# A change to a kernel

A Trainium2 kernel in raw Bass. Each change is traced through the code before it is run; then its result is given, and at the end why.

## The inputs

From the reference program:

~~~python
D_MODEL = 1024
BATCH = 1
SEQ = 1024
DEPTH = 1
GRID_W = 64
CTX_LEN = 256
N_MIXERS = 3
MIX_SHORTCONV = 0
MIX_HYENA = 1
MIX_ATTN = 2
CONV_W = 3
EPS = 1e-6
HY_ORDER = 2
HY_EMB = 33
HY_BANDS = (HY_EMB - 1) // 2
HY_FILTER_HIDDEN = 64
HY_FAST_DECAY = 0.3
HY_SLOW_DECAY = 1.5
HY_TARGET = 1e-2
HEAD_DIM = 128
N_Q_HEADS = D_MODEL // HEAD_DIM
N_KV_HEADS = 2
Q_PER_KV = N_Q_HEADS // N_KV_HEADS
AXIS_DIM = HEAD_DIM // 2
ROPE_THETA = 10000.0
Q_BLOCK = 128
N_EXPERTS = 16
EC_CAPACITY_FACTOR = 2
D_EXPERT = D_MODEL
CHUNK = 64
D_MLSTM = D_MODEL // 2
D_POOL = D_MODEL - D_MLSTM
N_HEADS = 4
HEAD_DIM_2 = D_MLSTM // N_HEADS
CONV_WIDTH = 4
POOL_WINDOWS = (2, 4, 8, 16)
N_POOL_GROUPS = len(POOL_WINDOWS)
POOL_GROUP_DIM = D_POOL // N_POOL_GROUPS
N_EXPERT_GROUPS = 4
EXPERTS_PER_GROUP = 8
N_EXPERTS_2 = N_EXPERT_GROUPS * EXPERTS_PER_GROUP
TOP_K = 2
D_EXPERT_2 = D_MODEL // 2
MOE_BLOCK = 128
COL_U = 0
COL_V = COL_U + D_MLSTM
COL_O = COL_V + D_MLSTM
def setup_inputs(seed=0):
    out = dict(first_inputs(seed))
    for name, value in second_inputs(seed + 1).items():
        if name != "x":
            out[name + "_2"] = value
    return out
def setup_inputs(seed=0):
    import zlib
    import numpy as np
    out = dict(_drawn_inputs(seed))
    spreads = {}
    factors = {'conv_b_2': 2.721,
     'b_igate_2': 64.0,
     'mlstm_norm_g_2': 4.834,
     'b_pool_2': 2.708,
     'b_router_group_2': 12.265,
     'b_router_expert_2': 4.507,
     'final_g_2': 7.713}
    for name, (base, spread) in spreads.items():
        noise = np.random.default_rng([zlib.crc32(name.encode()), seed]).standard_normal(out[name].shape)
        drawn = base * np.exp(spread * noise) if base else spread * noise
        out[name] = jnp.asarray(drawn.astype(out[name].dtype))
    for name, factor in factors.items():
        out[name] = (out[name] * factor).astype(out[name].dtype)
    return out
~~~

## The kernel

This version passes the check below. Parts that the changes do not touch are left out, as marked.

~~~python
from contextlib import ExitStack
import concourse.bass as bass
from concourse import mybir
from concourse.alu_op_type import AluOpType as ALU
F32 = mybir.dt.float32
F32R = mybir.dt.float32r
U32 = mybir.dt.uint32
ACT = mybir.ActivationFunctionType
AX = mybir.AxisListType.X
P = 128
D = 1024
T = 1024
NT = T // P
KD = D // P
# ... lines 15 to 26 left out
SEMS = """
    h2_done x1_done var2 rstd2 h2_out y_ready zs_hi tr2 h2T_ready sq2 zs_lo
    rt_done wait_passed ada_done split_done z_done y_half x1_half sq_half z_rest hy_rest z_early z_early_lo og_rest m1_lo hy_done pool_out m2_y final_done consts
    masks var_ready rstd_ready stored m1_tok m1_y_done rows_zero rows_in small_in
    silu_ready half_sum sq_done mod_ready tr_ready tr_hi split_hi f_part cv_done c_copied route1 e1_exp m1_used m1_hi
    m1_xT m1_xT_hi slots_ready m1_silu m1_hT m1_hT_hi if_zero gate_in if_hi v_even gate_exp branch d2_out uc_ready
    q_mm pm_ready pv hn_tr num_out final_in dve_steps cols_tr mod_mm xn_done
    tr_lo sums_out sums2_out sums_in row_cols row_tr row_copied rows_out rows_here c_here mid_tr tr_mid v_mm pool_steps neg_out mb_in mask_done exp_done small_ready small_exp sq_out intra_out kt_mm kw_out st_mm c_ready hd_out cell_w ov_l last_y last_out m2_row m2_dst rows_known aff_ready halves_out affT_tr m1_xT_lo m1_hid m1_hT_lo if_lo v_odd if_mm pool_mm k_mm k_out s_mm
    hn_ready q_out
"""
class Steps:
    def __init__(self, eng, sem):
        self.eng, self.sem, self.n, self.extra = eng, sem, 0, 0
    def mark(self, ins):
        ins.then_inc(self.sem, 1)
        self.n += 1
    def wait(self):
        self.eng.wait_ge(self.sem, self.extra + self.n)
def in_pairs(eng, count, body, steps=None, per=0):
# ... lines 46 to 59 left out
        steps.extra, steps.n = 0, at + per * turns
# ... lines 61 to 65 left out
def build(nc, ctx, io, out):
    def sb(name, shape, dt=F32, scope=ctx):
        return scope.enter_context(nc.sbuf_tensor(name, shape, dt))
# ... lines 69 to 84 left out
    gain = sb("gain", [P, 4, 8])
# ... lines 86 to 99 left out
    xz = sb("xz", [P, KD, T])
    ps = ctx.enter_context(nc.psum_tensor("ps", [P, 8, 512], F32))
# ... lines 102 to 111 left out
    vtmp = sb("vtmp", [P, 2, 512], scope=mixer)
# ... lines 113 to 221 left out
    S = {}
    for name in SEMS.split():
        S[name] = ctx.enter_context(nc.semaphore(name))
# ... lines 225 to 269 left out
    lines += [[(name, 2 * KD), (name + "_2", 2 * KD)] for name in ("tr_ready", "tr_hi", "tr_lo")]
# ... lines 271 to 275 left out
            past[name], done = done, done + count
    def sems(name, n):
        return [ctx.enter_context(nc.semaphore(f"{name}{s}")) for s in range(n)]
    ring_in = sems("ring_in", RING)
    x_in = sems("x_in", NT)
    xs_in, y_added = sems("xs_in", 2), sems("y_added", 2)
    m2_out = y_added
    xt_in, x1_out = sems("xt_in", 2), sems("x1_out", 2)
    XT_PAST = {"": 0, "_2": 16 * NT // 2}
    XS_PAST = 16 * E1 // 2
    block = ctx.enter_context(nc.Block())
    A, B = 0, 1
    SUMS = [[(B, 0, k) for k in range(8)] + [(B, 1, k) for k in range(2)],
            [(B, 1, k) for k in range(2, 8)] + [(B, 2, k) for k in range(4)],
            [(A, 2, k) for k in range(8)] + [(B, 2, k) for k in range(4, 8)],
            [(A, 3, k) for k in range(8)] + [(B, 3, k) for k in range(4)],
            [(A, 4, k) for k in range(8)] + [(B, 3, k) for k in range(4, 8)],
            [(A, 5, k) for k in range(8)] + [(B, 4, k) for k in range(4)],
            [(B, 4, k) for k in range(4, 8)] + [(B, 5, k) for k in range(8)],
            []]
    SUM_AT = [2 * KD + sum(len(SUMS[g]) for g in range(f)) for f in range(KD)]
    def summed(b, part):
        return next(SUM_AT[f] + i + 1 for f in range(KD) for i, at in enumerate(SUMS[f]) if at == (b, part, 7))
    def in_acc2(b, part):
        return b == B and part in (0, 2, 3, 4)
    SPLITS1, ADAS1 = 3 * KD + KD, 2 * KD + 4 * KD + 6 * KD
    used1 = [-(-(SPLITS1 - s) // SPLIT_RING) for s in range(SPLIT_RING)]
    used1 += [-(-(ADAS1 - s) // ADA_RING) for s in range(ADA_RING)] + [0] * (RING - SPLIT_RING - ADA_RING)
    def split_landed(eng, q, m):
        eng.wait_ge(ring_in[m % SPLIT_RING], 16 * (q + m // SPLIT_RING + 1))
    def ada_landed(eng, q, a):
        eng.wait_ge(ring_in[SPLIT_RING + a % ADA_RING], 16 * (q + a // ADA_RING + 1))
    def m1_landed(eng, e, c):
        eng.wait_ge(ring_in[c % RING], 16 * (used1[c % RING] + 2 * e + c // RING + 1))
    def settle(eng):
        eng.sem_inc(S["wait_passed"])
    def in_line(v):
        return v.rearrange("p t e -> p (t e)")
    def by_tile(v):
        return in_line(v).rearrange("p (e t) -> p t e", t=NT)
    def static(q):
# ... lines 317 to 322 stand in the diff
    w_out1 = io["sc_w_out"].rearrange("(k p) n -> p k n", p=P)
    ada1 = io["ada_w"].rearrange("(k p) n -> p k n", p=P)
    ada2 = io["ada_w_2"].rearrange("(k p) n -> p k n", p=P)
    moe_g, moe_u, moe_d = (io[n].rearrange("e (k p) n -> e p k n", p=P)
                           for n in ("moe_w_gate", "moe_w_up", "moe_w_down"))
    x_tiles = io["x"].rearrange("(t p) d -> p t d", p=P)
    x1_tiles = x1_dram.rearrange("(t p) d -> p t d", p=P)
    h2_tiles = h2_dram.rearrange("(t p) d -> p t d", p=P)
    w_in2, w_out2 = (io[n].rearrange("(k p) n -> p k n", p=P) for n in ("w_in_2", "w_out_2"))
    m2_g, m2_u = (io[n].rearrange("e (p k) n -> e p (k n)", p=P) for n in ("w_expert_gate_2", "w_expert_up_2"))
    m2_d = io["w_expert_down_2"].rearrange("e (k p) n -> e p k n", p=P)
    x3_tiles = x3_dram.rearrange("(t p) d -> p t d", p=P)
    h4_tiles = h4_dram.rearrange("(t p) d -> p t d", p=P)
    LAST_Z = {"": KD - 1, "_2": 3}
    FIRST_O, FIRST_P = 2 * F2, 3 * F2 + 8
    WINDOWS = (2, 4, 8, 16)
    D2_RING = 4
    def d2_at(m):
        return (m % D2_RING, m // D2_RING) if m < 20 else (m - 16, 0)
    d2_uses = [sum(d2_at(m)[0] == s for m in range(24)) for s in range(RING)]
    used2 = [u + 2 * E1 + d2_uses[s] for s, u in enumerate(used1)]
    def m2_at(q, r, c):
        if static(q):
            s = 2 * q + r
            n = c if s == 0 else 12 * s - 4 + c - (8 if s == E2 else 0)
            return n, n % RING, n % WSETS, n // RING
        n = 12 * r - 4 + c
        return 24 * q + n, n % RING, n % WSETS, 2 * q + n // RING
    def y_bank(q, e):
        return 0 if static(q) and e == E2 - 2 else 4
    def m2_steps(eng, body):
        for r in range(2):
            body(0, r)
        with eng.Fori(1, E2 // 2 - 1) as q:
            for r in range(2):
                body(q, r)
        for s in range(E2 - 2, E2 + 1):
            body(s // 2, s % 2)
    def overflow_blocks(eng, overflow):
        eng.wait_ge(S["ov_known"], 1 + past["ov_known"])
        blocks = eng.value_load(bexp_u[0:1, 0, NBLK:NBLK + 1], min_val=0, max_val=NOVF)
# ... lines 364 to 367 left out
        return blocks
    one_rows = [ring[:, 2 * t, :] for t in range(6)] + [xz[:, 6, :], sg]
    two_rows = [ring[:, 2 * t + 1, :] for t in range(6)] + [xz[:, 7, :], hid]
    x_rows = [(mH, mL)[t // WSETS][:, t % WSETS, :].bitcast(F32) for t in range(NT)]
    row_at = [{}, {}]
    at = [0, 0]
    for b, name, n in ((0, "c", 8), (0, "c_2", 8), (0, "ada_b", 48), (0, "norm_g", 16), (0, "norm1_g_2", 8),
                       (0, "norm2_g_2", 8), (0, "sc_conv", 24), (1, "ada_b_2", 48), (1, "conv_w_2", 16),
                       (1, "conv_b_2", 4), (1, "mlstm_norm_g_2", 4), (1, "mlstm_skip_2", 4), (1, "b_pool_2", 4),
                       (1, "pool_scale_2", 4), (1, "final_g_2", 8)):
        row_at[b][name] = (at[b], n)
        at[b] += n
    def col(name, j, n=1):
        b = 0 if name in row_at[0] else 1
        return cols[:, b, bass.ds(row_at[b][name][0] + j, n)]
    @block.sync
    def _(sp):
        def ada_chunk(src, q, a, k, j, first=False):
            if not first:
                sp.wait_ge(S["ada_done"], 4 * q + a - ADA_RING + 1)
                if not static(q):
                    settle(sp)
            sp.dma_start(ring[:, SPLIT_RING + a % ADA_RING, :],
                         src[:, k, bass.ds(D * j, D)]).then_inc(ring_in[SPLIT_RING + a % ADA_RING], 16)
        def split_chunk(src, q, m, n, first=False):
            if not first:
                sp.wait_ge(S["split_done"], 6 * q + m - SPLIT_RING + 1)
                if not static(q):
                    settle(sp)
            slot = ring[:, m % SPLIT_RING, :]
            sp.dma_start(slot.rearrange("p (k n) -> p k n", n=n) if n < D else slot,
                         src).then_inc(ring_in[m % SPLIT_RING], 16)
        def in_chunks(q, r):
            for p, part in enumerate((1, 2, 0)):
                split_chunk(w_in1[:, :, bass.ds((2 * q + r) * P + part * D, P)], q, 3 * r + p, P,
                            first=static(q) and q == 0)
        for a in range(ADA_RING):
            ada_chunk(ada1, 0, a, a % KD, a // KD, first=True)
        for a in range(ADA_RING, 12):
            ada_chunk(ada1, 0, a, a % KD, a // KD)
# ... lines 408 to 413 stand in the diff
            if f < KD - 1:
                in_chunks((f + 1) // 2, (f + 1) % 2)
            for i, (b, part, k) in enumerate(SUMS[f]):
                ada_chunk((ada1, ada2)[b], 0, SUM_AT[f] + i, k, part)
        for k in range(KD):
            split_chunk(w_out1[:, k, :], 4, k, D)
        def output_stage(b, residual):
            def o_step(q, r):
                s = 2 * q + r
                if not (static(q) and s == NT):
                    if not (static(q) and s < 2):
                        sp.wait_ge(x1_out[r], 16 * q + XT_PAST[b])
                        if not static(q):
                            settle(sp)
                        sp.wait_ge(S["h2_done" + b], s - 1 + past["h2_done" + b])
                        if not static(q):
                            settle(sp)
                    sp.dma_start(xt[:, r, :], residual[:, s, :]).then_inc(xt_in[r], 16)
            in_pairs(sp, NT + 1, o_step)
        sp.wait_ge(S["z_done"], KD)
        output_stage("", x_tiles)
        def m1_step(q, r):
            e = 2 * q + r
            for c in range(24):
                s = c % RING
                if static(q) and e == 0 and c < RING:
                    if s < SPLIT_RING:
                        sp.wait_ge(S["split_done"], s + 1 + SPLIT_RING * (used1[s] - 1))
                    elif s < SPLIT_RING + ADA_RING:
                        sp.wait_ge(S["ada_done"], s - SPLIT_RING + 1 + ADA_RING * (used1[s] - 1))
                else:
                    sp.wait_ge(S["m1_lo"], 24 * e + c - RING + 1)
                    if not static(q):
                        settle(sp)
                if c < 16:
                    n, kp = c // 8, (c % 8) // 2
                    src = (moe_g, moe_u)[c % 2][e, :, 2 * kp:2 * kp + 2, 512 * n:512 * n + 512]
                    dst = ring[:, s, :].rearrange("p (k n) -> p k n", k=2)
                else:
                    src, dst = moe_d[e, :, c - 16, :], ring[:, s, :]
# ... lines 454 to 518 left out
        for t in range(NT):
            sp.dma_start(x_rows[t], x3_tiles[:, t, :]).then_inc(x_in[t], 16)
        for t in range(NT):
            sp.wait_ge(S["final_done"], t + 1)
            sp.dma_start(out.rearrange("(t p) d -> p t d", p=P)[:, t, :], one_rows[t]).then_inc(x_in[t], 16)
        for t in range(NT):
            sp.wait_ge(x_in[t], 64)
    @block.gpsimd
    def _(pool):
# ... lines 528 to 554 left out
        for half in range(2):
# ... lines 556 to 558 left out
        for part in range(6):
            pool.wait_ge(S["ada_done"], summed(B, part))
# ... lines 561 to 630 left out
        for half in range(2):
# ... lines 632 to 640 left out
        steps = Steps(pool, S["pool_steps"])
        def step(ins):
            steps.mark(ins)
# ... lines 644 to 657 left out
        def pool_sums(g):
# ... lines 659 to 661 left out
            while span < WINDOWS[g]:
                to = tB[:] if span in (1, 4) else dst
                steps.mark(pool.tensor_copy(to[:, 0:span], src[:, 0:span]))
# ... lines 665 to 778 left out
            pool.wait_ge(m2_out[0], 16 * b + 16 * (E2 // 2) + XS_PAST)
            settle(pool)
            pool.wait_ge(S["m2_lo"], 12 * b + 12 * E2 + 11 + past["m2_lo"])
            settle(pool)
            pool.tensor_copy(tok_out[0][:], row_of[:, bass.ds(b + (E2 - 1), 1)]).then_inc(S["m2_row"], 1)
            gate_rows(gated, ys[1], slice(0, D))
            pool.wait_ge(S["m2_row"], 2 * b + 3 * (E2 - 1) + 2)
            settle(pool)
            scatter_rows(gated, tok_out[0]).then_inc(m2_out[0], 16)
        blocks = overflow_blocks(pool, overflow)
        pool.wait_ge(m2_out[1], 16 * (E2 // 2 - 1) + XS_PAST)
        pool.wait_ge(m2_out[0], 16 * blocks + 16 * (E2 // 2) + XS_PAST)
        settle(pool)
        pool.tensor_copy(last_tok[:], row_of[:, bass.ds(blocks + (E2 - 1), 1)]).then_inc(S["m2_row"], 1)
        for half in range(2):
            pool.wait_ge(S["last_y"], half + 1)
            gate_rows(ys[0], ys[0], slice(512 * half, 512 * half + 512))
        pool.wait_ge(S["m2_row"], 2 * blocks + 3 * (E2 - 1) + 3)
        settle(pool)
        scatter_rows(ys[0], last_tok).then_inc(S["last_out"], 16)
        for t in range(NT):
            pool.wait_ge(S["var_final"], t + 1 + past["var_final"])
            pool.tensor_tensor(stat[:, 10, t:t + 1], stat[:, 9, t:t + 1], neghalf[:, 0:1], ALU.pow).then_inc(S["rstd_final"], 1)
    @block.scalar
    def _(act):
        act.wait_ge(S["rows_zero"], 1)
        def row_load(b, name):
            first, n = row_at[b][name]
            act.dma_start(rows[first:first + n, b, :], io[name]).then_inc(
                S["c_here" if name in ("c", "c_2") else "rows_in"], 16)
        def x_load(t):
            act.dma_start(xz[:, t, :], x_tiles[:, t, :]).then_inc(x_in[t], 16)
        row_names = [(b, name) for b in range(2) for name in row_at[b]]
        for b, name in row_names[:2]:
            row_load(b, name)
        act.wait_ge(S["consts"], 3)
        act.activation(silu_c[:, 0:1], ones[:, 0:1], ACT.Silu).then_inc(S["silu_ready"], 1)
        for t in range(2):
            x_load(t)
        for b, name in row_names[2:6]:
            row_load(b, name)
# ... lines 820 to 826 stand in the diff
        def square(t):
            act.wait_ge(x_in[t], 16)
            if t:
                act.wait_ge(S["sq_done"], t)
            act.activation(gate_c[:], xz[:, t, :], ACT.Square,
                           accum_out=stat[:, 0, t:t + 1]).then_inc(S["sq_done"], 1)
        def normed_row1(t):
            act.wait_ge(S["rstd_ready"], t // 4 + 1)
            act.activation(xz[:, t, :], xz[:, t, :], ACT.Copy, scale=stat[:, 2, t:t + 1]).then_inc(S["xn_done"], 1)
        def split_hi(q, m, dst, freed=None):
            split_landed(act, q, m)
            if freed is not None:
                act.wait_ge(*freed)
            act.activation(dst, ring[:, m % SPLIT_RING, :], ACT.Copy).then_inc(S["split_hi"], 1)
        def in_splits(q, r):
            for p in range(3):
                m = 3 * r + p
# ... lines 844 to 850 stand in the diff
                    act.wait_ge(S["tr_lo"], g - 1)
                act.activation(vtmp[:, 1, :], ps[:, bank, :], ACT.Identity, bias=mod[:, 0, c:c + 1],
# ... lines 853 to 874 stand in the diff
            f = 2 * q + r
            act.wait_ge(S["f_part"], 3 * f + 1)
            if not (static(q) and f == 0):
                act.wait_ge(S["cv_done"], f)
            act.activation(gate_c[:].rearrange("p (a b) -> p a b", a=2), ps[:, 0:2, :],
                           ACT.Copy).then_inc(S["c_copied"], 1)
            if r == 0:
                in_splits(q, 1)
            elif not (static(q) and q == 3):
                in_splits(q + 1, 0)
        in_pairs(act, KD, f_step)
        def first_slice(b, slices, sem):
            if len(slices) == 1:
                act.wait_ge(S["z_done" if b == "" else "hy_done"], KD if b == "" else 4)
            k, n = slices[0], len(slices)
            act.activation(zsH[b][:, k:k + n, :], xz[:, k:k + n, 0:P], ACT.Copy).then_inc(S[sem], 1)
        def row_copy(b):
            act.wait_ge(S["row_tr" + b], 1 + past["row_tr" + b])
            act.activation(rowsT[:], ps[0:32, 6, 0:P], ACT.Copy).then_inc(S["row_copied" + b], 1)
        act.wait_ge(S["z_done"], KD - 1)
        act.wait_ge(S["f_part"], 3 * KD - 1)
        first_slice("", range(KD - 1), "z_early")
        row_copy("")
        def output_stage(b):
            def token_slice(q, r):
                t = 2 * q + r
                if not (static(q) and t < 2):
                    act.wait_ge(S["y_ready" + b], t - 1 + past["y_ready" + b])
                if static(q) and t == 1:
                    act.wait_ge(S["z_rest" if b == "" else "hy_rest"], 2)
                act.activation(zs[:, r, 0], xz[:, :, bass.ds(t * P, P)], ACT.Copy).then_inc(S["zs_hi" + b], 1)
            for k in range(KD):
                if b == "":
                    split_hi(4, k, woH[:, k, :], (S["f_part"], 3 * KD) if k == 0 else None)
                else:
                    if k == 3:
                        act.wait_ge(S["hy_rest"], 2)
                    d2_hi(16 + k)
                if k == 0:
                    first_slice(b, (LAST_Z[b],), "zs_hi" + b)
# ... lines 915 to 992 left out
        for t in range(NT):
            act.dma_start(xz[:, t, :], x1_tiles[:, t, :]).then_inc(x_in[t], 16)
        for t in range(NT):
            act.wait_ge(x_in[t], 32)
# ... lines 997 to 999 left out
        for g in range(16):
            half, c = g // KD, g % KD
            act.wait_ge(S["tr_ready_2"], g + 1 + past["tr_ready_2"])
            if g % 2:
                if g >= 3:
                    act.wait_ge(S["tr_lo_2"], g - 1 + past["tr_lo_2"])
                act.activation(tA[:, 512:T], ps[:, entry_bank(g), :], ACT.Identity, bias=mod[:, 1, c:c + 1],
                               scale=gain[:, 2, c:c + 1]).then_inc(S["tr_mid"], 1)
            act.activation(gH[:, c, half * 512:half * 512 + 512], ps[:, entry_bank(g), :], ACT.Identity,
                           bias=mod[:, 1, c:c + 1], scale=gain[:, 2, c:c + 1]).then_inc(S["tr_hi_2"], 1)
# ... lines 1010 to 1122 left out
        def y_copy(q, r):
# ... lines 1124 to 1126 left out
            bank = y_bank(q, e)
            act.activation(ys[r].rearrange("p (a b) -> p a b", a=2), ps[:, bank:bank + 2, :], ACT.Copy,
# ... lines 1129 to 1177 left out
            for j in range(2):
                act.wait_ge(S["m2_xT"], 2 * b + 2 * E2 + 2 + j + 1 + past["m2_xT"])
                act.activation(xsH[:, 0, 4 * j:4 * j + 4, :].rearrange("p a b -> p (a b)"), ps[:, 2 + j, :],
                               ACT.Copy).then_inc(S["m2_xT_hi"], 1)
        blocks = overflow_blocks(act, overflow)
        act.wait_ge(m2_out[0], 16 * (E2 // 2) + XS_PAST)
        act.wait_ge(S["m2_used"], 12 * blocks + 12 * E2 + past["m2_used"])
        settle(act)
        for half in range(2):
            act.activation(ys[0][:, 512 * half:512 * half + 512], ps[:, 4 + half, :], ACT.Copy,
                           scale=slot_w[:, bass.ds(blocks + (E2 - 1), 1)]).then_inc(S["last_y"], 1)
        for t in range(NT):
            act.wait_ge(x_in[t], 48)
            act.activation(two_rows[t], x_rows[t], ACT.Square,
                           accum_out=stat[:, 8, t:t + 1]).then_inc(S["sq_final"], 1)
    @block.vector
    def _(dve):
        steps = Steps(dve, S["dve_steps"])
        dve.memset(rows[:], 0.0).then_inc(S["rows_zero"], 1)
        steps.mark(dve.memset(cv[:], 0.0))
        def ada_sum(q, a, k, first, silu_col, acc=acc):
            ada_landed(dve, q, a)
            slot = ring[:, SPLIT_RING + a % ADA_RING, :]
            if first:
                ins = dve.tensor_scalar(acc[:], slot, silu_c[:, silu_col + k:silu_col + k + 1], None, ALU.mult)
            else:
                dve.wait_ge(S["ada_done"], 4 * q + a)
                ins = dve.scalar_tensor_tensor(out=acc[:], in0=slot, scalar=silu_c[:, silu_col + k:silu_col + k + 1],
                                               in1=acc[:], op0=ALU.mult, op1=ALU.add)
            ins.then_inc(S["ada_done"], 1)
        def split_lo(q, m, high, dst):
            dve.wait_ge(S["split_hi"], 6 * q + m + 1)
            dve.tensor_tensor(dst, ring[:, m % SPLIT_RING, :], high.bitcast(F32),
                              ALU.subtract).then_inc(S["split_done"], 1)
        def variances1(half):
            own = slice(4 * half, 4 * half + 4)
            dve.wait_ge(S["sq_done"], 4 * half + 4)
            dve.tensor_scalar(stat[:, 1, own], stat[:, 0, own], 1.0 / D, EPS, ALU.mult, ALU.add).then_inc(S["var_ready"], 1)
        dve.wait_ge(S["silu_ready"], 2)
        for a in range(2 * KD - 1):
# ... lines 1218 to 1225 stand in the diff
        for half in range(2):
            at = slice(512 * half, 512 * half + 512)
            dve.scalar_tensor_tensor(out=acc2[:, at], in0=last_chunk[:, at], scalar=silu_c[:, KD - 1:KD],
                                     in1=acc2[:, at], op0=ALU.mult, op1=ALU.add
                                     ).then_inc(S[("half_sum", "ada_done")[half]], 1)
        split_lo(0, 0, wH[:, 0, :], wL[:, 0, :])
        dve.wait_ge(S["cols_tr"], 3)
        dve.tensor_copy(cols[:], ps[:, 4, 0:2 * P].rearrange("p (a b) -> p a b", a=2)).then_inc(S["cols_ready"], 1)
        dve.wait_ge(S["cols_ready"], 1 + past["cols_ready"])
        dve.wait_ge(S["mod_mm"], 2)
        dve.tensor_tensor(mod[:, 0, 0:16], ps[:, 7, 256:272], col("ada_b", 0, 16), ALU.add).then_inc(S["mod_ready"], 1)
        dve.wait_ge(S["mod_ready"], 1)
        dve.tensor_scalar(gain[:, 0, :], mod[:, 0, 8:16], 1.0, None, ALU.add).then_inc(S["mod_ready"], 1)
        dve.wait_ge(S["mod_ready"], 2)
        dve.tensor_tensor(gain[:, 0, :], gain[:, 0, :], col("norm_g", 0, 8), ALU.mult).then_inc(S["mod_ready"], 1)
        dve.wait_ge(S["mod_ready"], 3)
        def token_lo(g):
            half, c = g // KD, g % KD
            dve.wait_ge(S["tr_hi"], g + 1)
            if g % 2:
                dve.wait_ge(S["mid_tr"], g // 2 + 1)
# ... lines 1247 to 1259 stand in the diff
            token_lo(g)
        def sums(f, b):
            for i, (of, part, k) in enumerate(SUMS[f]):
                if of != b:
                    continue
                if k == 0 and of == A:
                    dve.wait_ge(S["mod_mm"], part)
                    if part == 2:
                        dve.wait_ge(S["sums_out"], 16)
                if k == 0 and of == B and in_acc2(B, part) and part:
                    dve.wait_ge(S["sums2_out"], 16 * (1, 2, 3)[part - 2])
                if k == 0 and (of, part) == (B, 5):
                    dve.wait_ge(S["mod_mm"], 6)
                ada_sum(0, SUM_AT[f] + i, k, k == 0, 8 * of, acc2 if in_acc2(of, part) else acc)
        def row_columns(b, name, norm, norm_at):
            steps.mark(dve.tensor_tensor(mod[:, b, 16:48], ps[:, 7, 256 + 48 * b + 16:256 + 48 * b + 48],
                                         col(name, 16, 32), ALU.add))
            steps.wait()
            dve.scalar_tensor_tensor(out=mod[:, b, 32:40], in0=mod[:, b, 32:40], scalar=1.0, in1=col(norm, norm_at, 8),
                                     op0=ALU.add, op1=ALU.mult).then_inc(S["row_cols" + ("", "_2")[b]], 1)
        def first_rest(b, slices, early):
            k, n = slices[0], len(slices)
            if early:
                dve.wait_ge(S["z_early"], early)
            else:
                dve.wait_ge(S["zs_hi" + b], 1 + past["zs_hi" + b])
            ins = dve.tensor_tensor(zsL[b][:, k:k + n, :], xz[:, k:k + n, 0:P], zsH[b][:, k:k + n, :].bitcast(F32),
                                    ALU.subtract)
            ins.then_inc(S["z_early_lo" if early else "zs_lo" + b], 1)
        for f in range(KD):
            last = f == KD - 1
            if last:
                dve.wait_ge(S["mod_mm"], 6)
                dve.wait_ge(S["sums2_out"], 64)
                row_columns(0, "ada_b", "norm_g", 8)
            dve.wait_ge(S["f_part"], 3 * f + 2)
            dve.wait_ge(S["c_copied"], f + 1)
            steps.wait()
            dve.tensor_tensor(cv[:, 1:T + 1].rearrange("p (a b) -> p a b", a=2), ps[:, 2:4, :],
                              gate_c[:].rearrange("p (a b) -> p a b", a=2), ALU.mult).then_inc(S["cv_done"], 1)
            dve.wait_ge(S["cv_done"], f + 1)
            z = xz[:, f, :]
            steps.mark(dve.tensor_scalar(z, cv[:, 0:T], col("sc_conv", f), None, ALU.mult))
            for tap in (1, 2):
                steps.wait()
                steps.mark(dve.scalar_tensor_tensor(out=z, in0=cv[:, tap:tap + T], scalar=col("sc_conv", f + 8 * tap),
# ... lines 1306 to 1322 left out
        def output_stage(b):
# ... lines 1324 to 1344 left out
            def o_step(q, r):
# ... lines 1346 to 1354 left out
                for own in ((slice(0, 1), slice(1, 2)) if last else (slice(0, 2),)):
# ... lines 1356 to 1360 left out
                    steps.mark(dve.tensor_tensor(y3[:, own], ps[:, 2 * r + own.start:2 * r + own.stop, :], gate3[:, own],
# ... lines 1362 to 1365 left out
                    ins = dve.tensor_tensor(x3[:, own], x3[:, own], y3[:, own], ALU.add)
# ... lines 1367 to 1371 left out
                if last:
                    dve.wait_ge(S["sq_half"], 1 if b == "" else 2)
                    steps.mark(dve.tensor_tensor(stat[:, 4, 0:1], stat[:, 4, 0:1], stat[:, 7, 0:1], ALU.add))
# ... lines 1375 to 1381 left out
                steps.mark(dve.scalar_tensor_tensor(out=h2t[:], in0=xt[:, r, :], scalar=stat[:, 6, 0:1],
# ... lines 1383 to 1387 left out
        def step(ins):
            steps.mark(ins)
# ... lines 1390 to 1400 left out
        for half in range(2):
# ... lines 1402 to 1419 left out
        step(dve.scalar_tensor_tensor(out=gain[:, 2, :], in0=mod[:, 1, 8:16], scalar=1.0, in1=col("norm1_g_2", 0, 8),
# ... lines 1421 to 1448 left out
        def y_out(q, r):
# ... lines 1450 to 1452 left out
            steps.mark(dve.tensor_copy(tok_out[r][:], slot_tok[:, bass.ds(e, 1)]))
# ... lines 1454 to 1496 left out
        steps.mark(dve.memset(w_ifL[:].bitcast(F32), 0.0))
        dve.memset(w_ifH[:].bitcast(F32), 0.0).then_inc(S["if_zero"], 1)
        steps.mark(dve.memset(sm[:], 0.0))
# ... lines 1500 to 1510 left out
        for g in range(16):
# ... lines 1512 to 1518 left out
            else:
                if g >= 2:
                    dve.wait_ge(S["tr_lo_2"], g - 1 + past["tr_lo_2"])
                step(dve.tensor_scalar(tmp, ps[:, entry_bank(g), :], gain[:, 2, c:c + 1], mod[:, 1, c:c + 1], ALU.mult, ALU.add))
# ... lines 1523 to 1555 left out
        def conv_branch(i):
            dve.wait_ge(S["d2_out"], i + 1)
            step(dve.tensor_scalar(xz[:, i, :], tA[:], col("conv_w_2", 12 + i), None, ALU.mult))
            for back in (1, 2, 3):
                ins = dve.scalar_tensor_tensor(out=xz[:, i, back:T], in0=tA[:, 0:T - back],
# ... lines 1561 to 1566 left out
        def small_columns(h):
# ... lines 1568 to 1571 left out
            steps.mark(dve.tensor_tensor(sm[:, u, 0, :], gcol[:, 0, :, h], ends, ALU.add))
            steps.mark(dve.tensor_tensor(sm[:, u, 1, 1:NT], gcol[:, 2, 1:NT, h], ends[:, 0:NT - 1], ALU.subtract))
# ... lines 1574 to 1580 left out
        def chunk_states(h):
            dve.wait_ge(S["small_exp"], h + 1)
            for j in range(NT - 1):
# ... lines 1584 to 1590 left out
                else:
                    ins = dve.scalar_tensor_tensor(out=cst[:, j, :], in0=cst[:, j - 1, :], scalar=sm[:, h % 2, 2, j:j + 1],
# ... lines 1593 to 1597 left out
        def chunk_sums(h):
            for group, chunks in enumerate(((1, 2), (3, 4, 5), (6, 7))):
                dve.wait_ge(S["intra_out"], 3 * h + group + 1)
                for j in chunks:
                    ins = dve.scalar_tensor_tensor(out=num[:, j, :], in0=ps[:, 5 + 2 * (group % 2), (P + 1) * (j % 3):(P + 1) * (j % 3 + 1)],
                                                   scalar=sm[:, h % 2, 1, j:j + 1], in1=num[:, j, :],
                                                   op0=ALU.mult, op1=ALU.add)
                    if j != chunks[-1]:
                        steps.mark(ins)
                steps.wait()
                ins.then_inc(S["num_out"], 1)
        def head_norm(h):
# ... lines 1610 to 1614 left out
            steps.mark(dve.tensor_tensor(ms[:, 6, :], ms[:, 2, :], ms[:, 2, :], ALU.mult))
            steps.mark(dve.tensor_scalar(xz[:, h, :], xz[:, h, :], col("mlstm_skip_2", h), None, ALU.mult))
# ... lines 1617 to 1631 left out
        def pool_back(g):
            bank = 4 + 2 * (g % 2)
            dve.wait_ge(S["pool_mm"], g + 1)
            dve.tensor_scalar(xz[:, 4 + g, :].rearrange("p (a b) -> p a b", a=2), ps[:, bank:bank + 2, :],
# ... lines 1636 to 1717 left out
        for i in range(2):
            for g in range(4):
                steps.mark(dve.tensor_tensor(hot32[:, i, :, bass.ds(g, 8, step=4)], hot8[:, i],
# ... lines 1721 to 1760 left out
        steps.mark(times(early[:, :, 0, :], early, tokid[:], 2))
# ... lines 1762 to 1786 left out
        steps.mark(dve.tensor_copy(bexp_u[:, 0, NBLK:NBLK + 1], bexp[:, 3:4]))
        steps.mark(dve.memset(row_of[:, NBLK:NBLK + 1], T))
# ... lines 1789 to 1869 left out
                dve.wait_ge(S["m2_xT_hi"], 2 * b + 2 * E2 + 2 + j + 1 + past["m2_xT_hi"])
                part = xsH[:, 0, 4 * j:4 * j + 4, :].rearrange("p a b -> p (a b)")
                dve.tensor_tensor(xsL[:, 0, 4 * j:4 * j + 4, :].rearrange("p a b -> p (a b)"), ps[:, 2 + j, :],
                                  part.bitcast(F32), ALU.subtract).then_inc(S["m2_xT_lo"], 1)
        overflow_blocks(dve, overflow)
        def variance(t):
            dve.wait_ge(S["sq_final"], t + 1 + past["sq_final"])
            dve.tensor_scalar(stat[:, 9, t:t + 1], stat[:, 8, t:t + 1], 1.0 / D, EPS, ALU.mult,
                              ALU.add).then_inc(S["var_final"], 1)
        def finish(t):
            dve.wait_ge(S["rstd_final"], t + 1 + past["rstd_final"])
            dve.scalar_tensor_tensor(out=one_rows[t], in0=x_rows[t], scalar=stat[:, 10, t:t + 1], in1=final_row[:],
                                     op0=ALU.mult, op1=ALU.mult).then_inc(S["final_done"], 1)
        dve.wait_ge(S["final_in"], 16)
        for t in range(NT):
            variance(t)
            if t:
                finish(t - 1)
        finish(NT - 1)
    @block.tensor
    def _(pe):
        def three(outs, high, low, rhs, start, stop):
            for o, (rh, rl) in zip(outs, rhs):
                pe.matmul(o, high, rh, start=start, stop=False)
                pe.matmul(o, high, rl, start=False, stop=False)
            for o, (rh, _) in zip(outs, rhs):
                last = pe.matmul(o, low, rh, start=False, stop=stop)
            return last
        def busy(bank, count):
            for _ in range(count):
                pe.matmul(ps[:, bank, 0:P], ones[:], ones[:], start=True, stop=True)
        def sum_columns(group, source=acc):
            for c in range(KD):
                last = pe.matmul(ps[:, 7, bass.ds(256 + 8 * group + c, 1)], source[:, c * P:(c + 1) * P], ones[:, 0:1],
                                 start=True, stop=True)
            last.then_inc(S["mod_mm"], 1)
        pe.wait_ge(S["consts"], 4)
        pe.wait_ge(S["c_here"], 32)
        pe.transpose(ps[:, 6, 0:16], rows[0:16, 0, :], ident[0:16, 0:16]).then_inc(S["cols_tr"], 1)
        def token_transposes1(g):
# ... lines 1910 to 1918 stand in the diff
            return three([ps[:, 2 * p + h, :]], wH[:, p, k * P:(k + 1) * P], wL[:, p, k * P:(k + 1) * P],
                         [(hH[:, k, 512 * h:512 * h + 512], hL[:, k, 512 * h:512 * h + 512])], k == 0, k == KD - 1)
        pe.wait_ge(S["ada_done"], KD)
        sum_columns(0)
        for g in range(4):
            token_transposes1(g)
# ... lines 1925 to 1930 stand in the diff
            if c == KD // 2:
# ... lines 1932 to 1939 stand in the diff
                pe.wait_ge(S["tr_lo"], k + 1)
# ... lines 1941 to 1952 stand in the diff
                pe.wait_ge(S["split_done"], 3 * f + p + 1)
                pe.wait_ge(S[("c_copied", "cv_done", "z_done")[p]], f)
                for k in range(KD):
                    last = three([ps[:, 2 * p + h, :] for h in range(2)],
                                 wH[:, p, k * P:(k + 1) * P], wL[:, p, k * P:(k + 1) * P],
                                 [(hH[:, k, 512 * h:512 * h + 512], hL[:, k, 512 * h:512 * h + 512]) for h in range(2)],
                                 k == 0, k == KD - 1)
                last.then_inc(S["f_part"], 1)
                if p == 0 and not static(q):
                    pe.wait_ge(S["ada_done"], 24 * q + 12 * r + 8)
                    settle(pe)
                    sum_columns(2 * q + r - 1)
        def row_transpose(b):
            name = ("", "_2")[b]
            pe.wait_ge(S["row_cols" + name], 1 + past["row_cols" + name])
            pe.transpose(ps[0:32, 6, 0:P], mod[:, b, 16:48], ident[:]).then_inc(S["row_tr" + name], 1)
        in_pairs(pe, KD, f_step)
        row_transpose(0)
        def output_stage(b, router, width):
            def o_step(q, r):
                s = 2 * q + r
                first, final = static(q) and s == 0, static(q) and s == NT
                def transposes():
                    pe.wait_ge(S["h2_done" + b], s + past["h2_done" + b])
                    for c in range(KD):
                        last = pe.transpose(ps[:, 4 + c // 4, (c % 4) * P:(c % 4 + 1) * P], h2t[:, c * P:(c + 1) * P],
                                            ident[:])
                    last.then_inc(S["tr2" + b], 1)
                if not final:
                    zh, zl = (zsH[b], zsL[b]) if first else (zs[:, r, 0], zs[:, r, 1])
                    if first:
                        pe.wait_ge(S["z_early_lo"], 1 if b == "" else 3)
                    else:
                        pe.wait_ge(S["zs_lo" + b], s + 1 + past["zs_lo" + b])
                    if not (static(q) and s < 2):
                        pe.wait_ge(S["x1_done" + b], s - 1 + past["x1_done" + b])
                    last_tile = static(q) and s == NT - 1
                    for h, k in ((h, k) for h in range(2 if last_tile else 1) for k in range(KD)):
                        if not first and (h, k) == ((1, 4) if last_tile else (0, 6)):
                            transposes()
                        if first and k == LAST_Z[b]:
                            pe.wait_ge(S["zs_lo" + b], 1 + past["zs_lo" + b])
                        if first and k == 0:
                            busy(0, 9)
# ... lines 1997 to 2007 left out
                else:
                    busy(7, 17)
# ... lines 2010 to 2037 left out
        busy(1, 14)
# ... lines 2039 to 2049 left out
        busy(1, 8)
# ... lines 2051 to 2056 left out
        def m1_step(q, r):
# ... lines 2058 to 2060 left out
            for m in range(24):
                pe.wait_ge(S["m1_lo"], 24 * e + m + 1)
                if m < 16:
                    n, kp, u = m // 8, (m % 8) // 2, m % 2
                    bank = ps[:, n + 2 * u, :]
# ... lines 2066 to 2068 left out
                    for k2 in range(2):
                        k = 2 * kp + k2
                        w = slice(512 * k2, 512 * k2 + 512)
                        last = three([bank], xsH[:, r, k, :], xsL[:, r, k, :],
# ... lines 2073 to 2110 left out
        busy(0, 13)
# ... lines 2112 to 2140 left out
        def pair_matmul(bank, lhsT, rhs):
            for a in range(2):
                last = pe.matmul(ps[:, bank + a, :], lhsT, rhs[:, 512 * a:512 * a + 512], start=True, stop=True)
# ... lines 2144 to 2191 left out
        def head_values(h, group):
            bank = 4 + 2 * (group % 2)
# ... lines 2194 to 2202 left out
            for j in ((0, 1, 2), (3, 4, 5), (6, 7))[group]:
                at = slice((P + 1) * (j % 3), (P + 1) * (j % 3 + 1))
                last = pe.matmul(ps[:, bank, at], pm[h % 2][:, P * j:P * j + P], vt[:, j, h, :], start=True, stop=True)
                if j:
                    last = pe.matmul(ps[:, bank + 1, at], qT[h % 2][:, P * j:P * j + P], cst[:, j - 1, :],
# ... lines 2208 to 2243 left out
        for n in range(12):
            m, bank = 4 + n, 2 * (n % 2)
# ... lines 2246 to 2251 left out
            for k in range(KD):
                last = three([ps[:, bank + h, :] for h in range(2)],
# ... lines 2254 to 2262 left out
        busy(3, 40)
# ... lines 2264 to 2268 left out
        busy(3, 44)
# ... lines 2270 to 2275 left out
        busy(3, 14)
# ... lines 2277 to 2298 left out
        busy(3, 9)
# ... lines 2300 to 2393 left out
def kernel(**inputs):
# ... lines 2395 to 2399 left out
    for name, shape in SHAPES.items():
        arrays[f"in_{name}"] = np.ascontiguousarray(inputs[name]).reshape(shape)
        io[name] = nc.dram_tensor(f"in_{name}", shape, F32, kind="ExternalInput").ap()
# ... lines 2403 to 2406 left out
~~~

## The check

Each version is built for the chip and then run in the instruction-level simulator with its race detector on. The run must end, and the outputs must be finite and agree with the reference within bounds. A version can fail by a data race, a semaphore race, a deadlock, NaN or inf, wrong values, a read of memory that it has not written, or a refusal by the build. The simulator fills memory that was never written with NaN and refuses most reads of bytes that still belong to an earlier tile.

## Change 1, to the kernel above

~~~diff
--- before.py
+++ after.py
@@ -317,6 +317,8 @@
         return isinstance(q, int)
     def entry_bank(g):
         return 4 + g % 4 if g < 12 else 6 + g % 2
+    def opening_bank(g):
+        return (1, 3, 5, 6)[g % 4] if g < 12 else (3, 5, 6)[g % 3]
     def m1_waits(q, r, m):
         return not (static(q) and 2 * q + r == 0 and m < WSETS)
     w_in1 = io["sc_w_in"].rearrange("(k p) n -> p k n", p=P)
@@ -408,6 +410,8 @@
         split_chunk(w_in1[:, :, D:D + P], 0, 0, P, first=True)
         for a in range(12, 16):
             ada_chunk(ada1, 0, a, a % KD, a // KD)
+        for t in range(NT // 2, NT):
+            sp.dma_start(xz[:, t, :], x_tiles[:, t, :]).then_inc(x_in[t], 16)
         for p, part in ((1, 2), (2, 0)):
             split_chunk(w_in1[:, :, part * D:part * D + P], 0, p, P, first=True)
         for f in range(KD):
@@ -820,7 +824,7 @@
         act.wait_ge(S["cols_tr"], 1)
         act.wait_ge(S["silu_ready"], 1)
         act.activation(silu_c[:], ps[:, 6, 0:16], ACT.Silu).then_inc(S["silu_ready"], 1)
-        for t in range(2, NT):
+        for t in range(2, NT // 2):
             x_load(t)
         for b, name in row_names[6:]:
             row_load(b, name)
@@ -844,7 +848,7 @@
                 split_hi(q, m, wH[:, p, :], (S["f_part"], 6 * q + m - 2))
         def token_hi(g):
             half, c = g // KD, g % KD
-            bank = (1, 3, 5, 6)[g % 4]
+            bank = opening_bank(g)
             act.wait_ge(S["tr_ready"], g + 1)
             if g % 2:
                 if g >= 3:
@@ -853,22 +857,20 @@
                                scale=gain[:, 0, c:c + 1]).then_inc(S["mid_tr"], 1)
             act.activation(hH[:, c, half * 512:half * 512 + 512], ps[:, bank, :], ACT.Identity,
                            bias=mod[:, 0, c:c + 1], scale=gain[:, 0, c:c + 1]).then_inc(S["tr_hi"], 1)
-        for t in range(6):
+        for t in range(4):
             square(t)
-        normed_row1(0)
-        normed_row1(1)
-        square(6)
-        normed_row1(2)
-        square(7)
-        normed_row1(3)
+        for t in range(4):
+            normed_row1(t)
         split_hi(0, 0, wH[:, 0, :])
         for t in range(4, NT):
-            normed_row1(t)
+            square(t)
         act.wait_ge(S["mod_ready"], 3)
         for g in range(KD):
             token_hi(g)
         for p in (1, 2):
             split_hi(0, p, wH[:, p, :])
+        for t in range(4, NT):
+            normed_row1(t)
         for g in range(KD, 2 * KD):
             token_hi(g)
         def f_step(q, r):
@@ -1218,8 +1220,6 @@
             ada_sum(0, a, a % KD, a % KD == 0, 0, (acc, acc2)[a // KD])
             if a == 7:
                 variances1(0)
-            if a == 13:
-                variances1(1)
         ada_landed(dve, 0, 2 * KD - 1)
         dve.wait_ge(S["ada_done"], 2 * KD - 1)
         last_chunk = ring[:, SPLIT_RING + (2 * KD - 1) % ADA_RING, :]
@@ -1247,13 +1247,15 @@
             else:
                 if g >= 2:
                     dve.wait_ge(S["tr_lo"], g - 1)
-                steps.mark(dve.tensor_scalar(vtmp[:, 0, :], ps[:, (1, 3, 5, 6)[g % 4], :], gain[:, 0, c:c + 1],
+                steps.mark(dve.tensor_scalar(vtmp[:, 0, :], ps[:, opening_bank(g), :], gain[:, 0, c:c + 1],
                                              mod[:, 0, c:c + 1], ALU.mult, ALU.add))
                 steps.wait()
             at_g = (slice(None), c, slice(half * 512, half * 512 + 512))
             dve.tensor_tensor(hL[at_g], vtmp[:, g % 2, :], hH[at_g].bitcast(F32), ALU.subtract).then_inc(S["tr_lo"], 1)
         for g in range(KD):
             token_lo(g)
+            if g == 5:
+                variances1(1)
         for p in (1, 2):
             split_lo(0, p, wH[:, p, :], wL[:, p, :])
         for g in range(KD, 2 * KD):
@@ -1910,9 +1912,9 @@
             half, c = g // KD, g % KD
             pe.wait_ge(S["xn_done"], 4 * half + 4)
             if g >= 4:
-                pe.wait_ge(S["tr_lo"], g - 3)
+                pe.wait_ge(S["tr_lo"], g - 3 if g < 12 else g - 2)
             for j in range(4):
-                last = pe.transpose(ps[:, (1, 3, 5, 6)[g % 4], j * P:(j + 1) * P], xz[:, 4 * half + j, c * P:(c + 1) * P],
+                last = pe.transpose(ps[:, opening_bank(g), j * P:(j + 1) * P], xz[:, 4 * half + j, c * P:(c + 1) * P],
                                     ident[:])
             last.then_inc(S["tr_ready"], 1)
         def first_part(p, h, k):
@@ -1925,6 +1927,8 @@
         pe.wait_ge(S["rows_in"], 16 * (len(row_at[0]) + len(row_at[1]) - 2))
         for b in range(2):
             pe.transpose(ps[:, 4, b * P:(b + 1) * P], rows[:, b, :], ident[:]).then_inc(S["cols_tr"], 1)
+        pe.wait_ge(S["ada_done"], 2 * KD - 2)
+        busy(0, 7)
         for c in range(KD):
             if c == 0:
                 pe.wait_ge(S["half_sum"], 1)
@@ -1932,8 +1936,13 @@
                 pe.wait_ge(S["ada_done"], 2 * KD)
             last = pe.matmul(ps[:, 7, 264 + c:265 + c], acc2[:, c * P:(c + 1) * P], ones[:, 0:1], start=True, stop=True)
         last.then_inc(S["mod_mm"], 1)
-        after = {(0, 0): 4, (0, 1): 5, (0, 2): 6, (0, 3): 7, (0, 4): 8, (0, 5): 9, (0, 6): 10, (0, 7): 11,
-                 (1, 1): 12, (1, 3): 13, (1, 5): 14, (1, 7): 15}
+        after = {(0, 0): 4, (0, 1): 5, (0, 2): 6, (0, 3): 7, (1, 6): 8, (1, 7): 9, (2, 0): 10, (2, 1): 11,
+                 (2, 2): 12, (2, 3): 13, (2, 4): 14, (2, 6): 15}
+        busy(0, 3)
+        pe.wait_ge(S["mod_ready"], 3)
+        busy(0, 3)
+        pe.wait_ge(S["tr_hi"], 1)
+        busy(0, 2)
         for p in range(3):
             pe.wait_ge(S["split_done"], p + 1)
             for k in range(KD):
@@ -1941,12 +1950,12 @@
                 first_part(p, 0, k)
                 if (p, k) in after:
                     token_transposes1(after[p, k])
-        pe.wait_ge(S["tr_lo"], 2 * KD)
         def f_step(q, r):
             f = 2 * q + r
             for p in range(3):
                 if static(q) and f == 0:
                     for k in range(KD):
+                        pe.wait_ge(S["tr_lo"], KD + k + 1)
                         last = first_part(p, 1, k)
                     last.then_inc(S["f_part"], 1)
                     continue
~~~

### Trace

1. Hunks in order.
- New `opening_bank(g)`: banks 1,3,5,6 cyclic for g<12, then 3,5,6 by `g % 3`.
- SP: `xz[:, 4..7, :]` loads move here, on `x_in[t]`.
- ACT: its `x_load` loop stops at 4.
- `token_hi`: bank from `opening_bank`.
- ACT order becomes squares 0-3, rows 0-3 normed, `split_hi(0,0)`, squares 4-7, token_hi 0-7, split_hi 1 and 2, rows 4-7 normed, token_hi 8-15.
- DVE: `variances1(1)` moves from a==13 to after `token_lo(5)`; `token_lo` bank renamed.
- PE: `token_transposes1` waits `g - 2` from g=12 and uses the new bank; `busy(0, …)` calls and waits on `ada_done`, `mod_ready`, `tr_hi` are added; `after` is rewritten; the `tr_lo` wait for 16 becomes a per-k wait in `f_step`.

2. Loads. Does each tile still land once under its own semaphore? Tiles 0,1 come from the first ACT loop, 2,3 from `range(2, NT // 2)`, 4-7 from SP. Each adds 16 to its own `x_in[t]`, and `square(t)` waits for 16. The next printed addition (`x1_tiles`, waited as 32) comes long after on ACT, behind that wait. No printed code touches `xz` before these loads. The destination is SBUF, with no cast, so the SP queue is legal.

3. Can SP stall before the loads? `ada_chunk` for a=12..15 waits for `ada_done` at most 16 - ADA_RING. DVE's `ada_sum` needs `silu_ready` 2, which ACT raises before its squares, and the chunks; besides that only `variances1(0)` at a==7 needs ACT, namely `sq_done` 4. Squares 0-3 use tiles loaded by ACT. Tiles 4-7 are not needed by any DVE step in that loop now that `variances1(1)` has left it, so there is no cycle.

4. Norm chain. Square 4 waits for `x_in[4]` 16 and `sq_done` 4, writing `gate_c` as scratch in order. After square 7 `sq_done` is 8. `variances1(1)` waits for 8 and raises `var_ready` to 2; Pool's two-half loop gives `rstd_ready` (lines 556 to 558 are left out, unchanged). `normed_row1(4)` waits `t // 4 + 1` = 2, so the in-place write follows the square's read through `sq_done`, `var_ready` and `rstd_ready`. For t=0..3 the wait is 1, met from a==7.

5. Does delaying the second half starve Pool's later work? The printed statement after that loop is `pool.wait_ge(S["ada_done"], summed(B, part))`. `summed(B, 0)` is 16+8 = 24, reached only in DVE's later `sums`, well after `token_lo(5)`. Nothing printed earlier needs that work.

6. ACT against DVE. `token_hi(0)` needs `mod_ready` 3 and `tr_ready` 1. `mod_ready` needs DVE's `split_lo(0,0)`, hence `split_hi` 1, issued earlier on ACT; it also needs `cols_tr` 3 and `mod_mm` 2 from PE. DVE reaches `variances1(1)` after `tr_hi` 6, and ACT finished squares before that. ACT then does token_hi 6 and 7, splits 1 and 2, and the second norms. DVE's `split_lo(0,1)` waits for `split_hi` 2. Split order is 0,1,2 on both engines, so the counts name the right split. The chain is acyclic.

7. New PE waits. `ada_done` 14 is met by DVE's loop, which reaches 15. `mod_ready` 3 is waited after `last.then_inc(S["mod_mm"], 1)`, which supplies its own precondition. `tr_hi` 1 needs transposes 0-3, issued before, and `xn_done` 4. None asks for a later PE instruction.

8. `busy(0, …)` writes `ps[:, 0, 0:P]` from `ones`, ready since `consts` 4. Could it corrupt a reader? Bank 0's first printed reader is ACT's `ps[:, 0:2, :]` copy behind `f_part` 1. `first_part(0,0,0)` starts with start=True; the Trainium skill's PSUM page says such a first matmul clears the bank's bits and overwrites, and that matmuls complete in program order. The dummy values vanish.

9. Bank reuse by hand. g=4..11 reuse the bank of g-4, waiting `tr_lo` g-3. Then g=12 takes bank 3, last used by 9, waits 10. g=13 takes bank 5, last used by 10, waits 11. g=14 takes bank 6, last used by 11, waits 12. g=15 takes bank 3 again, last used by 12, waits 13. Each is exactly the previous occupant's count. Does `tr_lo` cover ACT? `token_lo(g)` waits `tr_hi` g+1, after ACT's `mid_tr` read on the same in-order engine, and its own even-g read is closed by `steps.wait()`. All three engines call the same `opening_bank`, so addresses agree.

10. `after` schedule. It names 4..15 once each. At p=0, k=0..3: transposes 4-7 wait `tr_lo` 1-4, and k=4..7 wait `tr_lo` 5-8, supplied by them. At (1,6): 8 waits `xn_done` 8; ACT gets there after splits 1 and 2, without needing g=8. At (2,0) and (2,1): 10 and 11 need `tr_lo` 7 and 8, and p=2's `split_done` 3 also precedes token_lo 8 on DVE. At (2,2): 12 needs `tr_lo` 10, with 8 and 9 already issued. At (2,3): 13 needs 11, and 10 is issued. At (2,4): 14 needs 12, and 11 is issued. At (2,6): 15 needs 13, and 12 is issued. No transpose waits on itself or a later one.

11. The removed 16-wait. `first_part(0,1,k)` reads `hH` and `hL` at k, columns 512..1023, written by g=8+k; the new wait is `KD + k + 1` = 9+k, exactly that count. It writes bank 1, whose last token is g=8, finished at `tr_lo` 9. Could ACT or DVE still be on bank 1 for g=12? That is why 12 onward avoid it: they use 3, 5, 6. Banks 3 and 5 are written only at p=1 and p=2, after p=0's k=7 waited for 16. First-half parts write banks 0, 2 and 4, no token bank. Bank 4 held the cols transposes; DVE's copy precedes `mod_ready`, which PE waits for.

12. Downstream. DVE's first write to `xz[:, 0, :]` waits `f_part` 2, behind all transposes. `gate_c` is overwritten by ACT behind `f_part` 1, after its squares. `vtmp[:, 1, :]` keeps its `tr_lo` g-1 wait, and `vtmp[:, 0, :]` keeps its DVE wait.

13. No fault emerges. The riskiest new access is the bank 1 write in `f_step` while tokens 9-15 are in flight; it is closed by `pe.wait_ge(S["tr_lo"], KD + k + 1)` together with `opening_bank` leaving bank 1 from g=12. The version should pass.

Verdict before the run: it passes the check (chance of passing: 91 in 100).

### Result

The version passed the check.

## Why change 1 passed

A near version failed with a data race:

~~~text
PsumBankConflict: PSUM bank conflict (core 0): PE WRITE(ps) and the earlier Activation READ(ps) both use PSUM bank 1, partitions 0-31, and nothing orders them: the earlier instruction is Activation instruction #59 and engine PE is only synchronized with Activation instructions through #58.
Prior Instruction I-2465 : ACT Activation wait:S[tr_ready]>=13 out=[dt.float32r@hH_set+4608:[[8192, 128], [1, 512]]] in=[dt.float32@ps_set+512:[[4096, 128], [1, 512]], dt.float32@mod_set+4:[[96, 128], [1, 1]], dt.float32@gain_set+4:[[32, 128], [1, 1]], 0] func=ActivationFunctionType.Identity  update:S[tr_hi]++1
[cut]
~~~

From that version to this one:

~~~diff
--- before.py
+++ after.py
@@ -318,4 +318,6 @@
     def entry_bank(g):
         return 4 + g % 4 if g < 12 else 6 + g % 2
+    def opening_bank(g):
+        return (1, 3, 5, 6)[g % 4] if g < 12 else (3, 5, 6)[g % 3]
     def m1_waits(q, r, m):
         return not (static(q) and 2 * q + r == 0 and m < WSETS)
@@ -847,5 +849,5 @@
         def token_hi(g):
             half, c = g // KD, g % KD
-            bank = (1, 3, 5, 6)[g % 4]
+            bank = opening_bank(g)
             act.wait_ge(S["tr_ready"], g + 1)
             if g % 2:
@@ -1246,5 +1248,5 @@
                 if g >= 2:
                     dve.wait_ge(S["tr_lo"], g - 1)
-                steps.mark(dve.tensor_scalar(vtmp[:, 0, :], ps[:, (1, 3, 5, 6)[g % 4], :], gain[:, 0, c:c + 1],
+                steps.mark(dve.tensor_scalar(vtmp[:, 0, :], ps[:, opening_bank(g), :], gain[:, 0, c:c + 1],
                                              mod[:, 0, c:c + 1], ALU.mult, ALU.add))
                 steps.wait()
@@ -1911,7 +1913,7 @@
             pe.wait_ge(S["xn_done"], 4 * half + 4)
             if g >= 4:
-                pe.wait_ge(S["tr_lo"], g - 3)
+                pe.wait_ge(S["tr_lo"], g - 3 if g < 12 else g - 2)
             for j in range(4):
-                last = pe.transpose(ps[:, (1, 3, 5, 6)[g % 4], j * P:(j + 1) * P], xz[:, 4 * half + j, c * P:(c + 1) * P],
+                last = pe.transpose(ps[:, opening_bank(g), j * P:(j + 1) * P], xz[:, 4 * half + j, c * P:(c + 1) * P],
                                     ident[:])
             last.then_inc(S["tr_ready"], 1)
~~~

The tightest place is the second-half product in `f_step`. The blanket `pe.wait_ge(S["tr_lo"], 2 * KD)` is gone, and `first_part(0, 1, k)` writes bank 1 behind a wait of its own for only `KD + k + 1`, which is 9 at k=0.

The near version shows the fault. Its ACT instruction waits `tr_ready>=13` and writes `hH_set+4608` (4·1024+512), so it is `token_hi(12)`, whose old bank `(1, 3, 5, 6)[12 % 4]` is 1. There transpose 15 waits `tr_lo` 15-3 = 12, so PE is ordered behind tokens 0-11 only, matching "only synchronized with Activation instructions through #58". The PE write is likely `first_part(0, 1, 0)`.

Here `opening_bank(12)` is 3, and bank 1's last token is 8, closed by `tr_lo` 9. The accompanying `g - 2` is needed because 12 to 15 reuse a bank after three tokens. It also makes transpose 15 wait for 13, so token 12 is already finished before `f_step`; by the code, that wait alone would order this pair (not run).

The deciding rule is the message's bank conflict. The Trainium skill's PSUM page agrees that different engines in one bank and quadrant collide.

On a chip. No chip run of this version is shown, and a pass in the simulator leaves that open.

The trace in hindsight. The forecast was right. Step 11 decided it, with the bank recount of step 9. One step is false. Step 13: "while tokens 9-15 are in flight". Transpose 15 is issued before `f_step` and waits `tr_lo` 15-2 = 13, so tokens 0-12 are finished and at most 13-15 are in flight, in banks 5, 6 and 3. Step 13's closing line is true but not the only one: that wait also orders token 12. The other counts hold: reuse waits 10, 11, 12, 13; `summed(B, 0)` is 24; operand waits 9+k. Steps 4 and 5 rest on Pool lines 556 to 558, left out under the header of the first loop; the pass settles that doubt for the simulator.

To carry over. When one wait for all evacuations of shared PSUM banks is split into per-slice waits, list for each bank its last occupant and check that the wait before the next write there, including waits carried by earlier instructions on that engine, reaches that occupant's count. When the bank rotation shortens, recount the reuse waits with it.
